# A change to a kernel

A Trainium2 kernel in raw Bass. Each change is traced through the code before it is run; then its result is given, and at the end why.

## The inputs

From the reference program:

~~~python
D_MODEL = 1024
BATCH = 1
SEQ = 512
DEPTH = 2
HEAD_DIM = 64
GROUP_HEADS = 4
GROUP_WIDTH = GROUP_HEADS * HEAD_DIM
N_GROUPS = 4
D_MIX = N_GROUPS * GROUP_WIDTH
NSA_HEADS = GROUP_HEADS
GDN_HEADS = GROUP_HEADS
MLSTM_HEADS = GROUP_HEADS
CMP_STRIDE = 16
CMP_BLOCK = 2 * CMP_STRIDE
CMP_HIDDEN = 256
SLC_BLOCK = 64
N_SLC = 16
N_LOCAL_SLC = 2
WINDOW = 512
Q_BLOCK = 128
FORCE = 1e6
N_BUCKETS = 32
MAX_DISTANCE = 128
SC_WIDTH = 3
GDN_CONV = 4
GDN_CHUNK = 64
MLSTM_CHUNK = 64
D_FF = 2816
N_SUBLAYERS = 3
EPS = 1e-6
D_IN = sum(s for _, s in IN_LAYOUT)
D_MIX_2 = D_MODEL
D_SGU = D_MIX_2 // 2
SGU_GROUPS = 4
SGU_GROUP_DIM = D_SGU // SGU_GROUPS
CHUNK = 128
D_ATTN = D_MIX_2 - D_SGU
N_HEADS = 4
HEAD_DIM_2 = D_ATTN // N_HEADS // 2
V_HEAD_DIM = 2 * HEAD_DIM_2
ROT_DIM = HEAD_DIM_2 // 4
ROPE_THETA = 500000.0
CONV_WIDTH = 3
D_IN_2 = 2 * D_SGU + 3 * D_ATTN
_first_inputs = second_inputs
_narrow_inputs = second_inputs
_drawn_inputs = setup_inputs
def setup_inputs(seed=0):
    out = dict(first_inputs(seed))
    for name, value in second_inputs(seed + 1).items():
        if name != "x":
            out[name + "_2"] = value
    return out
def setup_inputs(seed=0):
    import zlib
    import numpy as np
    out = dict(_drawn_inputs(seed))
    spreads = {}
    factors = {'q_norm_g': 8.0,
     'k_norm_g': 8.0,
     'gdn_norm_g': 8.0,
     'mlstm_norm_g': 8.0,
     'mix_norm_g': 2.828,
     'lambda_q1_2': 4.917,
     'lambda_k1_2': 3.483}
    for name, (base, spread) in spreads.items():
        noise = np.random.default_rng([zlib.crc32(name.encode()), seed]).standard_normal(out[name].shape)
        drawn = base * np.exp(spread * noise) if base else spread * noise
        out[name] = jnp.asarray(drawn.astype(out[name].dtype))
    for name, factor in factors.items():
        out[name] = (out[name] * factor).astype(out[name].dtype)
    return out
~~~

## The kernel

This version passes the check below. Parts that the changes do not touch are left out, as marked.

~~~python
from contextlib import ExitStack
import numpy as np
import concourse.bass as bass
from concourse import mybir
F32 = mybir.dt.float32
F32R = mybir.dt.float32r
I32 = mybir.dt.int32
ALU = mybir.AluOpType
ACT = mybir.ActivationFunctionType
AX = mybir.AxisListType
P = 128
T = 512
TT = T // P
D = 1024
KT = D // P
L = 2
# ... lines 17 to 70 left out
E_CW = E_LIN + 2
# ... lines 72 to 84 left out
PA_Q, PA_KS, PA_KW, PA_KC, PA_VC, PA_VSW, PS, PB_B, PB_C, PB_X = 0, 2, 3, 4, 5, 6, 7, 8, 10, 12
PC_Q, PC_K, PC_V, PC_Z, PD_Q, PD_K, PD_V, PD_O = 14, 16, 18, 20, 22, 24, 26, 28
R_I, R_F, R_AL, R_BE = 32, 64, 68, 96
K_BE, K_GC, K_A, K_M, NCOL = 12, 16, 20, 24, 28
H = 4
HD = 64
NB = 32
NCB = 31
MASKED = -1e30
Y_EARLY = (PA_Q, PA_Q + 1, PB_B, PB_B + 1, PD_O, PD_O + 1)
Y_HIGH = (PA_VSW, PS, PB_X, PB_X + 1, PC_V, PC_V + 1)
NE = len(Y_EARLY)
# ... lines 97 to 102 stand in the diff
              (PC_K, 1.0, 0), (PC_K + 1, 1.0, 0), (PC_Q, 64.0, 1), (PC_Q + 1, 64.0, 1))
NORM_BANK = (4, 4, 4, 4, 0, 1, 6, 7)
SCALE_BANK = (2, 3, 4, 7)
ORDER = (PS, PD_V, PD_V + 1, PD_K, PD_Q, PD_K + 1, PD_Q + 1, PA_KC, PA_VC, PD_O, PD_O + 1,
         PA_Q, PA_Q + 1, PA_KS, PA_KW, PA_VSW, PC_K, PC_K + 1, PC_V, PC_V + 1, PC_Q, PC_Q + 1,
         PB_X, PB_X + 1, PB_C, PB_C + 1, PB_B, PB_B + 1, PC_Z, PC_Z + 1)
# ... lines 109 to 127 left out
    at = {}
# ... lines 129 to 197 left out
    at = {}
# ... lines 199 to 229 left out
X_ID, X_ONE, X_BO, X_CM, X_CMT, X_SA, X_CS, X_SG, X_EPS = 0, P, 2 * P, 3 * P, 4 * P, 5 * P, 5 * P + 4, 5 * P + 32, 5 * P + 33
# ... lines 231 to 244 left out
FIRST_COUNTS = {"w_in0": 704, "w_in1": 704, "w_hi": 88, "w_lo": 88, "w_used": 88, "sil": 4, "g_mul": 4, "g_hi": 44,
# ... lines 246 to 252 left out
    "c_v2": 20, "c_kk": 4, "c_kq": 4, "c_qd": 3, "c_xt": 4, "c_nk": 24, "c_z": 24, "c_zc": 24, "c_xz": 20,
# ... lines 254 to 257 left out
    "a_tc": 32, "a_pv": 32, "a_yv": 20, "y_hi": 8, "y_lo": 8, "x_half": 3, "half_ps": 3, "x_part": 8, "c_zero": 4, "o_used": 6, "sq0": 7,
    "r_in0": 352, "r_in1": 288, "q_sum": 80, "q_hi": 140, "q_lo": 140,
    "q_p": 200, "q_c": 20, "q_v": 160, "q_s": 60, "t_s": 8, "t_hi": 8, "t_lo": 8, "t_d": 2}
SECOND_COUNTS = {"w_in0": 704, "w_in1": 704, "w_hi": 88, "w_lo": 88, "w_used": 88, "sil": 22, "g_mul": 22, "g_hi": 22,
# ... lines 262 to 264 left out
    "o_sq": 4, "o_v": 12, "o_rs": 4, "o_t": 4, "c_kt": 8, "c_v1": 8, "c_vt": 4, "c_a": 4, "c_v2": 8, "c_qd": 8,
# ... lines 266 to 298 left out
def n_o_red(k):
    return 4 * k - 3
def n_o_nrm(k):
    return 4 * k - 2
def n_o_y(k):
    return 4 * ((k - 1) // 2) + (k - 1) % 2 + 3
def n_c_ktc(k):
    return k
# ... lines 307 to 326 stand in the diff
def n_c_egp(k):
    return 2 + k
def n_c_seg(k):
    return 4 + k
def n_c_x0(k):
    return 20 + k
# ... lines 333 to 394 left out
def build(nc, a, out):
    ctx = ExitStack()
    with ctx:
# ... lines 398 to 406 left out
        TB = 4 * T
# ... lines 408 to 455 left out
        pm = place("pm", [P, 2 * FT, T], at=o_g)
# ... lines 457 to 494 left out
        COL = pmv("COL", 33.5, [P, TT, NCOL])
# ... lines 496 to 498 left out
        BG = pmv("BG", 33.84375, [P, TT, H])
        DD = pmv("DD", 33.875, [P, TT, H])
        HR = pmv("HR", 33.90625, [P, TT, H])
# ... lines 502 to 521 left out
        SEG = [htv(f"SEG{h}", h, [P, TT, P]) for h in range(H)]
        ZZ = SEG
        NN = [htv(f"NN{h}", 4 + h, [P, TT, P]) for h in range(H)]
        XX = [pmv(f"XX{h}", PD_Q + h, [P, TT, P]) for h in range(H)]
        PP = [pmv(f"PP{h}", (26, 27, 34, 35)[h], [P, TT, P]) for h in range(H)]
        QK = [pmv(f"QK{h}", 36 + h, [P, TT, P]) for h in range(H)]
        TMP = [pmv(f"TMP{i}", 40 + i, [P, TT, P]) for i in range(2)]
        NK = TMP
        KD = [htv(f"KD{i}", 12 + i, [P, TT, P]) for i in range(2)]
        KB = [htv(f"KB{i}", 14 + i, [P, TT, P]) for i in range(2)]
        VB = [htv(f"VB{i}", 10 + i, [P, TT, P]) for i in range(2)]
        KTM = [htv(f"KTM{i}", 8 + i, [P, TT, P]) for i in range(2)]
        VTM = [pmv(f"VTM{i}", PA_KS + i, [P, TT, P]) for i in range(2)]
        EGP = [pmv(f"EGP{i}", PA_KC + i, [P, T]) for i in range(2)]
        KBT = [pmv(f"KBT{i}", PC_V + i, [P, T]) for i in range(2)]
        UU = VTM
        WW = [pmv(f"WW{i}", PC_K + i, [P, T]) for i in range(2)]
        SSt = place("SSt", [P, 2, 2, P], at=o_misc - 4 * TB)
# ... lines 540 to 560 left out
        YA = pmv("YA", 42, [P, TT, H * HD])
# ... lines 562 to 593 left out
        RT = acc[:, :, :].rearrange("p a b -> p (a b)")
# ... lines 595 to 601 left out
        eps = cst[:, X_EPS:X_EPS + 1]
        eps64 = cst[:, X_E64:X_E64 + 1]
        bank = [ctx.enter_context(nc.psum_tensor(f"bank{i}", [P, 512], F32)) for i in range(8)]
# ... lines 605 to 608 left out
        def bc(ap, shape):
            return ap.broadcast_to(shape)
        S = Names()
        layer_sems = []
        names = {}
        def sem(name, layered=True):
# ... lines 615 to 619 left out
        S.const_in = sem("const_in", False)
        S.x_in = sem("x_in", False)
        S.x_turned = sem("x_turned", False)
        S.x_copied = sem("x_copied", False)
        S.tab_in = sem("tab_in", False)
        S.tab_set = sem("tab_set", False)
        S.bias_ps = sem("bias_ps", False)
        S.bias_sb = sem("bias_sb", False)
        S.bias_out = sem("bias_out", False)
        S.skew_in = sem("skew_in", False)
        S.bm_ps = sem("bm_ps", False)
        S.bm_set = sem("bm_set", False)
        S.cb_set = sem("cb_set", False)
        S.fin = sem("fin", False)
        S.stored = sem("stored", False)
        S.pos_in = sem("pos_in", False)
        S.trig_v = sem("trig_v", False)
        S.trig_a = sem("trig_a", False)
        S.flat = sem("flat", False)
        S.cond = sem("cond", False)
        S.sq0 = sem("sq0")
        S.sq0_used = sem("sq0_used", False)
        S.ada0_done = sem("ada0_done", False)
        S.w_in0 = sem("w_in0")
        S.w_in1 = sem("w_in1")
        S.w_hi = sem("w_hi")
        S.w_lo = sem("w_lo")
        S.w_used = sem("w_used")
        S.sil = sem("sil")
        S.g_mul = sem("g_mul")
        S.g_hi = sem("g_hi")
        S.g_lo = sem("g_lo")
        S.x_new = sem("x_new")
        S.x_mid = sem("x_mid")
        S.x_part = sem("x_part")
        S.r_in0 = sem("r_in0")
        S.r_in1 = sem("r_in1")
        S.r_in = [S.r_in0, S.r_in1]
        S.q_sum = sem("q_sum")
        S.q_hi = sem("q_hi")
        S.q_lo = sem("q_lo")
        S.q_p = sem("q_p")
        S.q_c = sem("q_c")
        S.q_v = sem("q_v")
        S.q_s = sem("q_s")
        S.t_s = sem("t_s")
        S.t_hi = sem("t_hi")
        S.t_lo = sem("t_lo")
        S.t_d = sem("t_d")
        S.c_zero = sem("c_zero")
        S.o_used = sem("o_used")
        S.x_half = sem("x_half")
        S.par_in = sem("par_in", False)
        S.ada_in0 = sem("ada_in0")
        S.ada_in1 = sem("ada_in1")
        S.ada_in2 = sem("ada_in2")
        S.ada_in3 = sem("ada_in3")
        S.ada_sum = sem("ada_sum")
        S.ada_done = sem("ada_done")
        S.mod_set = sem("mod_set")
        S.pool = sem("pool")
        S.sumsq = sem("sumsq")
        S.ms = sem("ms")
        S.ln = sem("ln")
        S.rstd = sem("rstd")
        S.last_sq = sem("last_sq")
        S.half_ps = sem("half_ps")
        S.hf = sem("hf")
        S.h_hi = sem("h_hi")
        S.h_lo = sem("h_lo")
        S.mixc_in0 = sem("mixc_in0")
        S.mixc_in1 = sem("mixc_in1")
        S.mixc_in2 = sem("mixc_in2")
        S.mixc_in3 = sem("mixc_in3")
        S.pm = sem("pm")
        S.cv = sem("cv")
        S.conv_silu = sem("conv_silu")
        S.g_sig = sem("g_sig")
        S.sm_v = sem("sm_v")
        S.sm_a = sem("sm_a")
        S.ar_ps = sem("ar_ps")
        S.colp = sem("colp")
        S.b_pool = sem("b_pool")
        S.b_cv = sem("b_cv")
        S.b_ss = sem("b_ss")
        S.b_rs = sem("b_rs")
        S.n_sq = sem("n_sq")
        S.n_ss = sem("n_ss")
        S.n_rs = sem("n_rs")
        S.n_out = sem("n_out")
        S.d_nmp = sem("d_nmp")
        S.d_nm = sem("d_nm")
        S.d_vt = sem("d_vt")
        S.d_vd = sem("d_vd")
        S.d_one = sem("d_one")
        S.d_s = sem("d_s")
        S.d_wd = sem("d_wd")
        S.d_wt = sem("d_wt")
        S.d_nd = sem("d_nd")
        S.d_post = sem("d_post")
        S.d_sv = sem("d_sv")
        S.o_sq = sem("o_sq")
        S.o_v = sem("o_v")
        S.o_rs = sem("o_rs")
        S.o_t = sem("o_t")
        S.c_kt = sem("c_kt")
        S.c_v1 = sem("c_v1")
        S.c_vt = sem("c_vt")
        S.c_a = sem("c_a")
        S.c_bp = sem("c_bp")
        S.c_gp = sem("c_gp")
        S.c_grp = sem("c_grp")
        S.c_v2 = sem("c_v2")
        S.c_kk = sem("c_kk")
        S.c_kq = sem("c_kq")
        S.c_qd = sem("c_qd")
        S.c_xt = sem("c_xt")
        S.c_nk = sem("c_nk")
        S.c_z = sem("c_z")
        S.c_zc = sem("c_zc")
        S.c_xz = sem("c_xz")
        S.c_xu = sem("c_xu")
        S.c_zp = sem("c_zp")
        S.c_pu = sem("c_pu")
        S.c_u = sem("c_u")
        S.c_uc = sem("c_uc")
        S.c_w = sem("c_w")
        S.c_wc = sem("c_wc")
        S.c_wp = sem("c_wp")
        S.c_vn = sem("c_vn")
        S.c_o = sem("c_o")
        S.c_od = sem("c_od")
        S.c_sp = sem("c_sp")
        S.c_st = sem("c_st")
        S.a_x2 = sem("a_x2")
        S.a_x2h = sem("a_x2h")
        S.a_x2l = sem("a_x2l")
        S.a_v = sem("a_v")
        S.a_v6 = sem("a_v6")
        S.a_yc = sem("a_yc")
        S.a_exp = sem("a_exp")
        S.a_cmp = sem("a_cmp")
        S.a_cv = sem("a_cv")
        S.a_s = sem("a_s")
        S.a_l = sem("a_l")
        S.a_nm = sem("a_nm")
        S.a_e = sem("a_e")
        S.a_t = sem("a_t")
        S.a_tc = sem("a_tc")
        S.a_pv = sem("a_pv")
        S.a_yv = sem("a_yv")
        S.y_hi = sem("y_hi")
        S.y_lo = sem("y_lo")
        S.w_in = [S.w_in0, S.w_in1]
        S.ws_in = S.ada_in0
        S.bs_in = S.ada_in1
        S.ws_set = S.b_pool
# ... lines 777 to 813 left out
        def at(s, n):
            return base[s.num] + n
# ... lines 816 to 968 left out
        def _(act):
# ... lines 970 to 1022 left out
            def group2(f, q):
                act.wait_ge(S.q_sum, of(S.q_sum, f, 4, 0, count(4, 0, q) + 2))
                act.activation(G2[0], sA[:, :, :], ACT.Copy).then_inc(S.q_hi, 1)
            def group3(f, q):
                act.wait_ge(S.q_sum, of(S.q_sum, f, 4, 0, count(4, 0, q) + 4))
                act.activation(G3[0], sB[:, :, :], ACT.Copy).then_inc(S.q_hi, 1)
            def keep_p1(f, q):
                after(f, q, 1)
                act.activation(p1s, P_OUT[1], ACT.Copy).then_inc(S.q_c, 1)
            def g_high(f, q):
                tile = q + 2 - (NC if q >= Q_A else 0)
                act.wait_ge(S.q_v, of(S.q_v, f, 7, 1, n_g(q)))
                act.activation(gHc[:, tile, :], gf[:, :], ACT.Copy).then_inc(S.g_hi, 1)
            def down_high(u, j, half):
# ... lines 1037 to 1039 left out
                act.activation(high, raw[:, 0:KH, :], ACT.Copy).then_inc(S.w_hi, 1)
# ... lines 1041 to 1090 left out
            def ffn(f, sub, ubase, udn, between=None, after=None):
# ... lines 1092 to 1096 left out
                def pair_high(i):
                    act.wait_ge(S.g_mul, at(S.g_mul, 2 * f + i + 1))
                    act.activation(gHc[:, i, :], gf[:, :], ACT.Copy).then_inc(S.g_hi, 1)
# ... lines 1100 to 1135 left out
            def log_exp():
                act.preload_act_table_set("natural_log_exp_and_others")
# ... lines 1138 to 1164 left out
            def inverse_root(dst, src, scale, bias, out):
                act.activation(dst, src, ACT.Ln, bias=bias, scale=scale).then_inc(S.ln, 1)
                logs[0] += 1
                act.wait_ge(S.ln, at(S.ln, logs[0]))
                act.activation(dst, dst, ACT.Exp, scale=-0.5).then_inc(out, 1)
            def inverse_roots(ns):
                for n in ns:
                    act.wait_ge(S.n_ss, at(S.n_ss, n + 1))
                    o = bank[NORM_BANK[n]]
                    act.activation(o[:, :], o[:, :], ACT.Ln, bias=eps64 if HEAD_NORMS[n][2] else eps,
                                   scale=HEAD_NORMS[n][1]).then_inc(S.ln, 1)
                    logs[0] += 1
                act.wait_ge(S.ln, at(S.ln, logs[0]))
                for n in ns:
                    o = bank[NORM_BANK[n]]
                    act.activation(o[:, :], o[:, :], ACT.Exp, scale=-0.5).then_inc(S.n_rs, 1)
            def head_out(n):
                act.wait_ge(S.o_v, at(S.o_v, n_o_red(n + 1)))
                inverse_root(HR[:, :, :], HR[:, :, :], 1.0 / HD, eps, S.o_rs)
            def weights_d(u):
# ... lines 1185 to 1188 left out
                act.activation(WT_[:, u % 2, j * P:(j + 1) * P], WD[:, u % 2, :], ACT.Exp,
                               bias=COL[:, j, K_A + h:K_A + h + 1]).then_inc(S.d_wt, 1)
                if j < TT - 1:
                    act.activation(WT_[:, u % 2, (j + 1) * P:], NM[h][:, (j + 1) * P:], ACT.Exp,
                                   bias=COL[:, j, K_A + h:K_A + h + 1]).then_inc(S.d_wt, 1)
            def softmax_a(n, h):
                i, b = n // 2, n % 2
                if n:
# ... lines 1197 to 1201 left out
                    act.activation(PTR[h][:, 0:w], bank[6 + h % 2][:, 0:w], ACT.Copy).then_inc(S.a_tc, 1)
# ... lines 1203 to 1209 left out
            def step(name, *k):
                r = slice(R_F, R_F + 8)
                if name == "gates":
                    act.activation(sma[r, :], par[r, C_SMA:C_SMA + 1], ACT.Exp).then_inc(S.sm_a, 1)
                    act.wait_ge(S.sm_v, at(S.sm_v, 2))
                    act.activation(smt[r, :], smt[r, :], ACT.Exp, scale=-1.0).then_inc(S.sm_a, 1)
# ... lines 1216 to 1221 left out
                elif name == "d_scales":
                    for h in range(H):
                        act.wait_ge(S.d_nmp, at(S.d_nmp, h + 1))
                        act.activation(NM[h], bank[SCALE_BANK[h]][:, :], ACT.Copy, scale=-1.0).then_inc(S.d_nm, 1)
                elif name == "gate_exps":
                    act.wait_ge(S.sm_v, at(S.sm_v, n_cols(1)))
                    act.activation(EM[:, :, :], COL[:, :, K_M:K_M + 4], ACT.Exp, scale=-1.0).then_inc(S.sm_a, 1)
                    act.activation(EGC[:, :, :], COL[:, :, K_GC:K_GC + 4], ACT.Exp).then_inc(S.sm_a, 1)
                elif name == "blocks":
                    act.wait_ge(S.a_x2, at(S.a_x2, 5 * k[0] + 5))
                    act.activation(X2HL[k[0]][:, :, 0:32], X2[:, :, :], ACT.Copy).then_inc(S.a_x2h, 1)
                elif name == "d":
                    weights_d(*k)
                elif name == "d_gate":
# ... lines 1236 to 1238 left out
                    log_exp()
# ... lines 1240 to 1245 left out
                elif name == "silu":
                    for i in range(k[0], k[0] + 2):
                        act.wait_ge(S.cv, at(S.cv, 4 * (i + 1)))
                        act.activation(pm[:, PC_Q + CONVS[i], :], cv[:, i % 2, :], ACT.Silu).then_inc(S.conv_silu, 1)
                    log_exp()
                elif name == "hid_exp":
                    act.wait_ge(S.a_v, at(S.a_v, n_a_hb(1)))
                    act.activation(HIE[:, :, :], HID[:, :, :], ACT.Exp, scale=-1.0).then_inc(S.a_exp, 1)
                elif name == "keys_norm":
                    act.wait_ge(S.a_cmp, at(S.a_cmp, 5))
                    inverse_root(KCQ[:, :], bank[5][:, 160:192], 1.0 / HD, eps, S.a_exp)
# ... lines 1257 to 1259 left out
                elif name == "c_turn":
                    act.wait_ge(S.a_cmp, at(S.a_cmp, 7))
                    act.activation(PCT[:, :, :], bank[5][:, :].rearrange("p (t c) -> p t c", t=TT), ACT.Copy).then_inc(S.a_exp, 1)
# ... lines 1263 to 1274 left out
            def mix_c():
                for p in range(2):
                    act.wait_ge(S.c_vt, at(S.c_vt, p + 1))
                    act.activation(VTM[p][:, :, :], bank[2 + p][:, :].rearrange("p (t c) -> p t c", t=TT),
                                   ACT.Copy).then_inc(S.c_a, 1)
                for p in range(2):
                    act.wait_ge(S.c_gp, at(S.c_gp, p + 1))
                    act.activation(EGP[p][:, :], bank[6 + p][:, :], ACT.Exp).then_inc(S.c_a, 1)
                for h in range(H):
                    act.wait_ge(S.c_v1, at(S.c_v1, n_c_tmp(h + 1)))
# ... lines 1285 to 1307 stand in the diff
                        act.wait_ge(S.o_v, at(S.o_v, n_o_y(2)))
                        early_high(4)
                    elif k == 3:
                        act.wait_ge(S.o_v, at(S.o_v, n_o_y(4)))
                        early_high(0)
# ... lines 1313 to 1317 left out
                for p in range(2):
                    act.wait_ge(S.c_w, at(S.c_w, p + 1))
                    act.activation(WW[p][:, :], bank[2 + p][:, :], ACT.Copy).then_inc(S.c_wc, 1)
                def out_high(u, tiles=NE):
                    hi(U_OUT + u, (U_OUT + u) // 2 + 1, tiles, u % 2)
                for t in range(TT):
                    act.wait_ge(S.c_o, at(S.c_o, t + 1))
                    act.activation(OD[:, t, :], bank[5 + t % 2][:, 0:H * HD], ACT.Copy).then_inc(S.c_od, 1)
# ... lines 1326 to 1329 left out
                for j in range(2):
                    act.wait_ge(S.o_v, at(S.o_v, n_o_y(5 + j)))
                    act.activation(hH[:, j, :], pm[:, PC_Z + j, :], ACT.Copy).then_inc(S.y_hi, 1)
                out_high(9, KT)
            def early_high(i0):
                for i in (i0, i0 + 1):
                    act.activation(YH[i][:, :], pm[:, Y_EARLY[i], :], ACT.Copy).then_inc(S.y_hi, 1)
# ... lines 1337 to 1346 left out
            for k in range(KT):
                act.wait_ge(S.x_turned, k + 1)
                act.activation(xT[:, k, :], bank[k][:, :], ACT.Copy).then_inc(S.x_copied, 1)
# ... lines 1350 to 1359 left out
            act.activation(BROW[:, 0:512], bank[0][0:H, :], ACT.Copy)
# ... lines 1361 to 1368 left out
            def bias_tables():
                for h in range(H):
                    act.wait_ge(S.bm_ps, h + 1)
                    act.activation(bm[:, h, :], bank[4 + h][:, :], ACT.Copy).then_inc(S.bm_set, 1)
# ... lines 1373 to 1393 left out
            def attend(n):
                b = n % 2
                if 2 <= n < 18:
# ... lines 1397 to 1401 left out
                    act.activation(ADT[b][:, 0:w], bank[4][:, 0:w], ACT.Copy).then_inc(S.s_tsb, 1)
                if n < 16:
                    w = (n % TT + 1) * P
                    act.wait_ge(S.s_neg, at(S.s_neg, n + 1))
                    for m in range(2):
                        act.activation(LG[b][:, m, 0:w], LG[b][:, m, 0:w], ACT.Exp, bias=NX2[:, b, m:m + 1],
                                       scale=HD ** -0.5, accum_out=SM2[:, b, m:m + 1]).then_inc(S.s_exp, 1)
            def y_root(h):
                act.wait_ge(S.o_v, at(S.o_v, 3 * h + 1))
                inverse_root(HR2[:, :, h], HR2[:, :, h], 1.0 / P, eps, S.o_rs)
            def step2(name, *k):
# ... lines 1413 to 1420 left out
                elif name == "v_roots":
                    for g in range(4):
                        act.wait_ge(S.n_ss, at(S.n_ss, g + 1))
                        act.activation(bank[2 + g][:, :], bank[2 + g][:, :], ACT.Ln, bias=eps, scale=1.0 / P).then_inc(S.ln, 1)
                        logs[0] += 1
                    act.wait_ge(S.ln, at(S.ln, logs[0]))
                    for g in range(4):
                        act.activation(bank[2 + g][:, :], bank[2 + g][:, :], ACT.Exp, scale=-0.5).then_inc(S.n_rs, 1)
                elif name == "v_turn":
                    for g in range(4):
                        act.wait_ge(S.vg_t, at(S.vg_t, g + 1))
                        act.activation(VG[g][:, :, :], bank[2 + g][:, :].rearrange("p (t c) -> p t c", t=TT),
                                       ACT.Copy).then_inc(S.vg_sb, 1)
                elif name == "values":
                    h, = k
                    act.wait_ge(S.va_t, at(S.va_t, h + 1))
                    act.activation(VA[h], bank[7][:, :].rearrange("p (t c) -> p t c", t=TT), ACT.Copy).then_inc(S.va_sb, 1)
# ... lines 1438 to 1441 left out
                elif name == "y_split":
                    act.wait_ge(S.o_v, at(S.o_v, 3 * k[0] + 3))
# ... lines 1444 to 1453 left out
            def y_high(i):
                act.activation(YH2[i], pm[:, Y2_TILES[i], :], ACT.Copy).then_inc(S.y_hi, 1)
# ... lines 1456 to 1458 left out
            def out_high(m):
                act.wait_ge(S.w_in[m % 2], at(S.w_in[m % 2], 16 * ((V_OUT + m) // 2 + 1)))
                act.wait_ge(S.w_used, at(S.w_used, V_OUT + OUT2_FREED[m]))
                act.activation(W3[OUT2_W[m]][0][:, 0:KT, :], wR[m % 2][:, 0:KT, :], ACT.Copy).then_inc(S.w_hi, 1)
# ... lines 1463 to 1465 left out
            def mixers2():
# ... lines 1467 to 1479 left out
                act.wait_ge(S.o_v, at(S.o_v, 12))
# ... lines 1481 to 1484 left out
            def up2(ubase, next_tiles):
                def last_tap(i, half, b):
                    tile = i + FT * half
                    act.activation(xn[:, half, :], bank[b][:, :], ACT.Identity, bias=par[:, bass.ds(E_CB + tile, 1)],
                                   scale=par[:, bass.ds(E_CW + 3 * tile + 2, 1)]).then_inc(S.f_tap, 1)
# ... lines 1490 to 1531 left out
            for t in range(TT):
                act.wait_ge(S.x_turned, KT + TT + t + 1)
                act.activation(xin[:, t, D // 2:D], bank[LAST_BANK[t][1]][:, :], ACT.Identity,
                               scale=RT[:, t:t + 1]).then_inc(S.x_copied, 1)
        @block.vector
        def _(dve):
# ... lines 1538 to 1911 left out
            def head_reduce(n, oq):
                dve.wait_ge(S.o_sq, at(S.o_sq, n + 1))
                dve.tensor_reduce(HR[:, :, :], oq[:, :, :].rearrange("p t (h d) -> p t h d", h=H), AX.X,
                                  ALU.add).then_inc(S.o_v, 1)
            def head_scale(n, od):
                dve.wait_ge(S.o_rs, at(S.o_rs, n + 1))
                o = od[:, :, :].rearrange("p t (h d) -> p (t h) d", h=H)
                dve.tensor_tensor(o, o, bc(HR[:, :, :].rearrange("p t h -> p (t h)").unsqueeze(2), [P, TT * H, HD]),
                                  ALU.mult).then_inc(S.o_v, 1)
            def head_tiles(n, gain, tile):
                for j in range(2):
                    dve.wait_ge(S.o_t, at(S.o_t, 2 * n + j + 1))
                    y = pm[:, tile + j, :]
                    dve.scalar_tensor_tensor(y, bank[2 + j][:, :], col(gain), y, ALU.mult, ALU.mult).then_inc(S.o_v, 1)
            def numden(h):
# ... lines 1927 to 1937 left out
                dve.tensor_tensor(ODD[:, :, h * HD:(h + 1) * HD], nd[:, :, 0:HD],
                                  bc(DD[:, :, 1:2], [P, TT, HD]), ALU.mult).then_inc(S.d_post, 1)
# ... lines 1940 to 1958 left out
            def combine(i):
# ... lines 1960 to 1965 left out
                dve.tensor_tensor(c, c, COL[:, i, 0:12].rearrange("p (h b) -> p b h", b=3)[:, 1:3, :], ALU.mult).then_inc(S.a_yv, 1)
# ... lines 1967 to 1995 left out
            def step(name, *k):
# ... lines 1997 to 2021 left out
                elif name == "columns":
                    dve.wait_ge(S.colp, at(S.colp, 1))
                    dve.tensor_copy(COL[:, :, :], bank[6][:, 0:TT * NCOL].rearrange("p (t c) -> p t c", t=TT)).then_inc(S.sm_v, 1)
                elif name == "gate_exps":
# ... lines 2026 to 2028 left out
                    dve.tensor_tensor(BG[:, :, :], COL[:, :, K_BE:K_BE + 4], EGC[:, :, :], ALU.mult).then_inc(S.sm_v, 1)
# ... lines 2030 to 2050 left out
                elif name == "conv":
                    i, d = k
                    j = CONVS[i]
                    if d == 0:
                        dve.wait_ge(S.pm, at(S.pm, landed(PC_Q + j)))
# ... lines 2056 to 2083 left out
            def mixers_in():
# ... lines 2085 to 2105 left out
                dve.tensor_reduce(HR[:, 0, :], YQ[:, :, :], AX.X, ALU.add).then_inc(S.o_v, 1)
            def mix_c():
                v4 = lambda b: bank[b][:, :].rearrange("p (t c) -> p t c", t=TT)
                for p in range(2):
                    dve.wait_ge(S.c_kt, at(S.c_kt, p + 1))
                    dve.tensor_copy(KTM[p][:, :, :], v4(p)).then_inc(S.c_v1, 1)
                for p in range(2):
                    dve.wait_ge(S.c_bp, at(S.c_bp, p + 1))
                    dve.wait_ge(S.c_vt, at(S.c_vt, 2))
                    dve.tensor_tensor(KBT[p][:, :], pm[:, PC_K + p, :], bank[4 + p][:, :], ALU.mult).then_inc(S.c_v1, 1)
# ... lines 2116 to 2155 stand in the diff
                        if not last:
                            dve.wait_ge(S.c_xz, at(S.c_xz, u + 1))
                            dve.tensor_tensor(XX[h][:, :, :], XX[h][:, :, :], v4(4 + h % 2), ALU.subtract).then_inc(S.c_xu, 1)
                        dve.wait_ge(S.c_zp, at(S.c_zp, u + 1))
                        if last:
                            r, c = slice(0, HD), slice(HD, P)
                            dve.tensor_scalar(PP[h][r, :, c], v4(6 + h % 2)[r, :, c], -1.0, None, ALU.mult).then_inc(S.c_pu, 1)
                        else:
                            dve.tensor_tensor(PP[h][:, :, :], PP[h][:, :, :], v4(6 + h % 2), ALU.subtract).then_inc(S.c_pu, 1)
                def early_low(i0):
                    for n in range(2):
                        i = i0 + n
                        dve.wait_ge(S.y_hi, at(S.y_hi, (3, 5, 1)[i0 // 2] + n))
                        dve.tensor_tensor(YL[i][:, :], pm[:, Y_EARLY[i], :], YH[i][:, :].bitcast(F32), ALU.subtract).then_inc(S.y_lo, 1)
# ... lines 2170 to 2175 stand in the diff
                                              ALU.mult).then_inc(S.o_v, 1)
                        dve.wait_ge(S.b_rs, at(S.b_rs, 1))
                        for j in range(2):
                            y = pm[:, PB_B + j, :]
                            dve.scalar_tensor_tensor(y, y, col(C_MIXB + j), bank[5][:, :], ALU.mult, ALU.mult).then_inc(S.n_out, 1)
# ... lines 2181 to 2188 left out
                for p in range(2):
                    dve.wait_ge(S.c_u, at(S.c_u, p + 1))
                    dve.tensor_copy(UU[p][:, :, :], v4(p)).then_inc(S.c_uc, 1)
# ... lines 2192 to 2205 left out
                def state(t):
# ... lines 2207 to 2210 left out
                    else:
                        dve.wait_ge(S.c_qd, at(S.c_qd, 3))
                    for h in range(H):
                        r = slice(h % 2 * HD, (h % 2 + 1) * HD)
                        new, old = (SSt[r, (t + n) % 2, h // 2, r] for n in (1, 0))
                        if t:
                            dve.scalar_tensor_tensor(new, old, EGP[h // 2][r, (t + 1) * P - 1:(t + 1) * P],
# ... lines 2218 to 2408 left out
            def y_reduce(h):
                dve.wait_ge(S.o_sq, at(S.o_sq, h + 1))
                dve.tensor_reduce(HR2[:, :, h], YDQ[:, :, h * P:(h + 1) * P], AX.X, ALU.add).then_inc(S.o_v, 1)
            def y_scale(h):
                dve.wait_ge(S.o_rs, at(S.o_rs, h + 1))
                o = YD[:, :, h * P:(h + 1) * P]
                dve.tensor_tensor(o, o, bc(HR2[:, :, h:h + 1], [P, TT, P]), ALU.mult).then_inc(S.o_v, 1)
            def y_out(h):
                dve.wait_ge(S.o_t, at(S.o_t, h + 1))
                dve.tensor_scalar(pm[:, QY + h, :], bank[7][:, :], col(E_SUB), col(E_LIN + 1), ALU.mult,
                                  ALU.mult).then_inc(S.o_v, 1)
# ... lines 2420 to 2431 left out
            def step2(name, *k):
# ... lines 2433 to 2445 left out
                elif name == "v_bias":
                    dve.wait_ge(S.bs_in, at(S.bs_in, 16))
                    for g in range(4):
                        dve.wait_ge(S.mixed, at(S.mixed, g + 1))
                        dve.tensor_tensor(pm[:, QV + g, :].rearrange("p (t c) -> p t c", t=TT),
                                          bank[2 + g][:, :].rearrange("p (t c) -> p t c", t=TT),
                                          bc(BS[:, g:g + 1, :], [P, TT, P]), ALU.add).then_inc(S.mix_b, 1)
# ... lines 2453 to 2566 left out
        def _(pool):
# ... lines 2568 to 2589 left out
            def mixers_in():
# ... lines 2591 to 2613 left out
                    pool.tensor_tensor(y, y, pm[:, PB_X + j, :], ALU.mult).then_inc(S.b_pool, 1)
                    pool.wait_ge(S.b_pool, at(S.b_pool, n_b_y(j + 1)))
                    pool.tensor_tensor(pm[:, PB_C + j, :], y, y, ALU.mult).then_inc(S.b_pool, 1)
                pool.wait_ge(S.a_yc, at(S.a_yc, 4))
                pool.tensor_tensor(YQ[:, :, :], YA[:, :, :], YA[:, :, :], ALU.mult).then_inc(S.o_sq, 1)
            def head_out(n, ready, count):
# ... lines 2620 to 2640 stand in the diff
                for h in range(H):
                    pool.wait_ge(S.c_pu, at(S.c_pu, 17 + h))
# ... lines 2643 to 2648 stand in the diff
                for n in range(32):
                    c = 31 - n
                    mm = pool.tensor_copy(cb[:, :, :, n], sk[:, c:c + 8 * TT - 7:8, :, 0])
                mm.then_inc(S.cb_set, 1)
            def ffn(f, n, ubase, udn, between=None):
                def sums(q, i):
# ... lines 2655 to 2712 left out
            def layer2(l):
                square_sum(-KT, 0)
                pool.wait_ge(S.ws_in, at(S.ws_in, 16))
                pool.tensor_tensor(WS[:, :, :], WS[:, :, :], bc(tri.unsqueeze(1), [P, 4, P]), ALU.mult).then_inc(S.ws_set, 1)
# ... lines 2717 to 2738 left out
        def _(pe):
# ... lines 2740 to 2838 left out
                def half(o, w, k0, start):
                    wh, wl = w
                    for k in range(TT):
                        r = k0 + k
                        pe.matmul(o, wh[:, k, :], hH[:, r, :], start=start and k == 0, stop=False)
                        pe.matmul(o, wl[:, k, :], hH[:, r, :], start=False, stop=False)
                        mm = pe.matmul(o, wh[:, k, :], hL[:, r, :], start=False, stop=not start and k == TT - 1)
                    return mm
# ... lines 2847 to 3008 left out
            def turn_tiles(b, src, sem):
                for t in range(TT):
                    mm = pe.transpose(bank[b][:, t * P:(t + 1) * P], src(t), ident)
                mm.then_inc(sem, 1)
            def head_out(n, src=None, b=2):
                pe.wait_ge(S.o_v, at(S.o_v, n_o_nrm(n + 1)))
                for j in range(2):
                    turn_tiles(b + j, lambda t: (src or OD)[:, t, j * P:(j + 1) * P], S.o_t)
            def half(h):
                return slice(h % 2 * HD, (h % 2 + 1) * HD)
# ... lines 3019 to 3058 left out
            def attention_a(n, h):
# ... lines 3060 to 3063 left out
                if n < 2 * TT and h % 2 == 0:
                    if u == 0:
                        pe.wait_ge(S.n_out, at(S.n_out, 4))
                        pe.wait_ge(S.o_v, at(S.o_v, n_o_y(2)))
# ... lines 3068 to 3189 left out
            def mix_c():
                pe.wait_ge(S.conv_silu, at(S.conv_silu, 4))
                pe.wait_ge(S.a_l, at(S.a_l, 8 * H))
                for p in range(2):
                    turn_tiles(2 + p, lambda t: pm[:, PC_V + p, t * P:(t + 1) * P], S.c_vt)
                pe.wait_ge(S.n_out, at(S.n_out, 6))
                for p in range(2):
                    turn_tiles(p, lambda t: pm[:, PC_K + p, t * P:(t + 1) * P], S.c_kt)
                pe.wait_ge(S.a_yv, at(S.a_yv, n_a_y(TT - 1)))
                pe.wait_ge(S.a_yc, at(S.a_yc, 3))
                for p in range(2):
                    r = R_BE + 2 * p
                    for e in range(2):
                        mm = pe.matmul(bank[4 + p][half(e), :], bc(ident[:, r + e:r + e + 1], [P, HD]), pm[:, PS, :],
# ... lines 3204 to 3206 left out
                for p in range(2):
                    r = R_AL + 2 * p
                    for e in range(2):
                        mm = pe.matmul(bank[6 + p][half(e), :], bc(ident[:, r + e:r + e + 1], [P, HD]), pm[:, PS, :],
                                       start=True, stop=True)
                    mm.then_inc(S.c_gp, 1)
                pe.wait_ge(S.c_v1, at(S.c_v1, n_c_ktc(2)))
                pe.wait_ge(S.c_a, at(S.c_a, n_c_vtc(2)))
                for h in range(H):
                    pe.matmul(bank[h][:, :], bc(ident[:, R_AL + h:R_AL + h + 1], [P, P]), pm[:, PS, :], start=True,
# ... lines 3217 to 3240 stand in the diff
                    return slice(t * P + HD, (t + 1) * P)
                def square(k, h, last):
                    u = 4 * k + h - 4
# ... lines 3244 to 3249 stand in the diff
                        pe.wait_ge(S.n_out, at(S.n_out, len(HEAD_NORMS) + 2))
                    if last:
                        for t in range(TT):
                            mm = pe.matmul(bank[6 + h % 2][half(0), corner(t)], ZZ[h][half(1), t, half(0)], PP[h][half(1), t, half(1)],
                                           start=True, stop=True)
                    else:
                        for t in range(TT):
                            for e in range(2):
                                mm = pe.matmul(bank[4 + h % 2][half(e), block64(t, e)], PP[h][half(e), t, half(e)],
                                               ZZ[h][half(e), t, half(e)], start=True, stop=True)
                        mm.then_inc(S.c_xz, 1)
                        for t in range(TT):
                            for e in range(2):
                                mm = pe.matmul(bank[6 + h % 2][half(e), block64(t, e)], ZZ[h][half(e), t, half(e)],
                                               PP[h][half(e), t, half(e)], start=True, stop=True)
                    mm.then_inc(S.c_zp, 1)
# ... lines 3266 to 3271 stand in the diff
                            if last:
                                mm = pe.matmul(bank[h][half(1), block64(t, 0)], NK[h % 2][half(0), t, half(1)],
                                               XX[h][half(0), t, half(0)], start=True, stop=True)
                            else:
                                for e in range(2):
                                    mm = pe.matmul(bank[h][half(e), block64(t, e)], NK[h % 2][half(e), t, half(e)],
                                                   XX[h][half(e), t, half(e)], start=True, stop=True)
# ... lines 3279 to 3285 left out
                pe.wait_ge(S.o_v, at(S.o_v, n_o_nrm(2)))
                for j in range(2):
                    turn_tiles(A_BANK[j], lambda t: YA[:, t, j * P:(j + 1) * P], S.o_t)
# ... lines 3289 to 3338 left out
            def mix_c_scan():
                pe.wait_ge(S.c_pu, at(S.c_pu, 24))
                pe.wait_ge(S.c_zero, at(S.c_zero, H))
                pe.wait_ge(S.c_v1, at(S.c_v1, n_c_kb(H)))
                pe.wait_ge(S.c_v1, at(S.c_v1, n_c_vb(H)))
# ... lines 3344 to 3358 left out
                pe.wait_ge(S.c_qd, at(S.c_qd, 2))
                pe.wait_ge(S.c_v2, at(S.c_v2, n_c_kd(H)))
# ... lines 3361 to 3442 left out
            def y_turn(h):
# ... lines 3444 to 3446 left out
                elif h >= 2:
                    pe.wait_ge(S.o_v, at(S.o_v, 3 * (h - 1) + 3))
                pe.wait_ge(S.o_v, at(S.o_v, 3 * h + 2))
                turn_tiles(7, lambda t: YD[:, t, h * P:(h + 1) * P], S.o_t)
            def step2(name, *k):
# ... lines 3452 to 3469 left out
                elif name == "rope":
# ... lines 3471 to 3477 left out
                    if c >= 6:
                        pe.wait_ge(S.o_v, at(S.o_v, 3))
# ... lines 3480 to 3672 left out
def layout(inputs):
# ... lines 3674 to 3706 left out
    cols = lambda v: v.reshape(L, -1, P).transpose(0, 2, 1)
# ... lines 3708 to 3743 left out
~~~

## The check

Each version is built for the chip and then run in the instruction-level simulator with its race detector on. The run must end, and the outputs must be finite and agree with the reference within bounds. A version can fail by a data race, a semaphore race, a deadlock, NaN or inf, wrong values, a read of memory that it has not written, or a refusal by the build. The simulator fills memory that was never written with NaN and refuses most reads of bytes that still belong to an earlier tile. The race detector takes semaphore waits and drains, with what follows from them, as order. Queue order serves between TensorE's matmuls and transposes, except in the row-tile case below; on another engine it does not order a compute instruction's write after an earlier compute instruction's read, whatever the distance. It also counts as data races, when nothing orders them, two engines on one PSUM bank and 32-partition quadrant, reads included; two matmuls from different row tiles of one tiling mode into one bank and quadrant; and two Pool instructions in which different Q7 cores both read or both write the same 16 partitions, the cores being counted from each operand's start partition. A wait on an engine's compute instruction covers its earlier compute instructions. Most reads of SBUF or PSUM bytes last written under another tensor's name are refused, padding included.

## Change 1, to the kernel above

~~~diff
--- before.py
+++ after.py
@@ -97,6 +97,8 @@
 K_EARLY = (0, 1, 2, 3, 6, 7)
 K_LATE = (4, 5)
 A_BANK = (4, 6)
+TURN_BANK = (0, 1, 4, 5)
+KQ_BANK = (6, 7, 2, 3)
 PARTS = {"turned": (0, 6), "first_state": (6, 12), "u1": (12, 15), "s1": (15, 18), "u2": (18, 21), "s2": (21, 24),
          "u3": (24, 30), "last": (30, 42), "normed": (42, 48)}
 HEAD_NORMS = ((PA_Q, 1.0, 1), (PA_Q + 1, 1.0, 1), (PA_KS, 1.0 / HD, 0), (PA_KW, 1.0 / HD, 0),
@@ -307,20 +309,20 @@
 def n_c_kbt(k):
     return 2 + k
 def n_c_kb(k):
-    return 3 + 2 * k
+    return (5, 9, 13, 15)[k - 1]
 def n_c_vb(k):
-    return 4 + 2 * k
+    return (6, 11, 14, 16)[k - 1]
 def n_c_tmp(k):
-    return 12 + k
+    return (7, 8, 10, 12)[k - 1]
+def n_c_nn(k):
+    return (1, 2, 7, 8)[k - 1]
+def n_c_n0(k):
+    return (3, 5, 9, 11)[k - 1]
+def n_c_p0(k):
+    return (4, 6, 10, 12)[k - 1]
+def n_c_qk(k):
+    return 11 + 2 * k
 def n_c_kd(k):
-    return 3 * k - 2
-def n_c_nn(k):
-    return 3 * k - 1
-def n_c_qk(k):
-    return 3 * k
-def n_c_n0(k):
-    return 11 + 2 * k
-def n_c_p0(k):
     return 12 + 2 * k
 def n_c_vtc(k):
     return k
@@ -1285,23 +1287,29 @@
                     for t in range(TT):
                         act.activation(SEG[h][:, t, :], TMP[h % 2][:, t, :], ACT.Exp,
                                        bias=NGC[:, t, h:h + 1]).then_inc(S.c_a, 1)
-                for h in range(H):
-                    act.wait_ge(S.c_xt, at(S.c_xt, h + 1))
-                    act.activation(XX[h][:, :, :], bank[h][:, :].rearrange("p (t c) -> p t c", t=TT),
-                                   ACT.Copy).then_inc(S.c_a, 1)
+                act.wait_ge(S.o_v, at(S.o_v, n_o_red(2)))
+                inverse_root(HR[:, 0:1, :], HR[:, 0:1, :], 1.0 / (2 * P), eps, S.o_rs)
+                act.wait_ge(S.o_rs, at(S.o_rs, 2))
+                for t in range(TT):
+                    mm = act.activation(YA[:, t, :], YA[:, t, :], ACT.Copy, scale=HR[:, 0, t:t + 1])
+                mm.then_inc(S.o_v, 1)
                 act.wait_ge(S.pm, at(S.pm, N_IN))
                 for j in range(2):
                     act.activation(pm[:, PC_Z + j, :], pm[:, PC_Z + j, :], ACT.Silu)
-                log_exp()
-                act.wait_ge(S.o_v, at(S.o_v, n_o_red(2)))
-                inverse_root(HR[:, 0:1, :], HR[:, 0:1, :], 1.0 / (2 * P), eps, S.o_rs)
+                for h in range(H):
+                    act.wait_ge(S.c_xt, at(S.c_xt, h + 1))
+                    act.activation(XX[h][:, :, :], bank[TURN_BANK[h]][:, :].rearrange("p (t c) -> p t c", t=TT),
+                                   ACT.Copy).then_inc(S.c_a, 1)
                 for k in range(1, 7):
                     for h in range(H):
                         act.wait_ge(S.c_z, at(S.c_z, 4 * k + h - 3))
+                        if k == 1:
+                            act.wait_ge(S.c_v2, at(S.c_v2, n_c_kd(h + 1)))
                         r, c = (slice(HD, P), slice(0, HD)) if k == 6 else (slice(0, P), slice(0, P))
                         act.activation(ZZ[h][r, :, c], bank[h][r, :].rearrange("p (t c) -> p t c", t=TT)[:, :, c],
                                        ACT.Copy).then_inc(S.c_zc, 1)
                     if k == 1:
+                        log_exp()
                         act.wait_ge(S.b_ss, at(S.b_ss, 1))
                         inverse_root(bank[5][:, :], bank[5][:, :], 1.0 / (2 * P), eps, S.b_rs)
                     elif k == 2:
@@ -2116,40 +2124,55 @@
                 dve.wait_ge(S.sm_v, at(S.sm_v, n_bg(1)))
                 dve.wait_ge(S.c_v1, at(S.c_v1, n_c_ktc(2)))
                 dve.wait_ge(S.c_a, at(S.c_a, n_c_vtc(2)))
-                for p in range(2):
-                    for half in range(2):
-                        h = 2 * p + half
-                        f = slice(half * HD, (half + 1) * HD)
-                        dve.tensor_tensor(KB[p][:, :, f], KTM[p][:, :, f], bc(BG[:, :, h:h + 1], [P, TT, HD]),
-                                          ALU.mult).then_inc(S.c_v1, 1)
-                        dve.tensor_tensor(VB[p][:, :, f], VTM[p][:, :, f],
-                                          bc(COL[:, :, K_BE + h:K_BE + h + 1], [P, TT, HD]), ALU.mult).then_inc(S.c_v1, 1)
-                for h in range(H):
+                def cols(h):
+                    return slice(h % 2 * HD, (h % 2 + 1) * HD)
+                def scaled_k(h):
+                    dve.tensor_tensor(KB[h // 2][:, :, cols(h)], KTM[h // 2][:, :, cols(h)], bc(BG[:, :, h:h + 1], [P, TT, HD]),
+                                      ALU.mult).then_inc(S.c_v1, 1)
+                def scaled_v(h):
+                    dve.tensor_tensor(VB[h // 2][:, :, cols(h)], VTM[h // 2][:, :, cols(h)],
+                                      bc(COL[:, :, K_BE + h:K_BE + h + 1], [P, TT, HD]), ALU.mult).then_inc(S.c_v1, 1)
+                def masked(h):
                     dve.wait_ge(S.c_grp, at(S.c_grp, h + 1))
                     if h >= 2:
                         dve.wait_ge(S.c_a, at(S.c_a, n_c_seg(TT * (h - 1))))
                     dve.tensor_tensor(TMP[h % 2][:, :, :], v4(h), bc(causalT.unsqueeze(1), [P, TT, P]),
                                       ALU.add).then_inc(S.c_v1, 1)
-                for h in range(H):
-                    p, f = h // 2, slice(h % 2 * HD, (h % 2 + 1) * HD)
+                def keys(h):
                     dve.wait_ge(S.c_a, at(S.c_a, n_c_seg(TT * (h + 1))))
-                    dve.tensor_tensor(KD[p][:, :, f], KTM[p][:, :, f], bc(SEG[h][:, :, P - 1:P], [P, TT, HD]),
-                                      ALU.mult).then_inc(S.c_v2, 1)
                     dve.wait_ge(S.c_kk, at(S.c_kk, h + 1))
                     dve.tensor_tensor(NN[h][:, :, :], v4(4 + h % 2), SEG[h][:, :, :], ALU.mult).then_inc(S.c_v2, 1)
-                    dve.wait_ge(S.c_kq, at(S.c_kq, h + 1))
-                    dve.tensor_tensor(QK[h][:, :, :], v4(6 + h % 2), SEG[h][:, :, :], ALU.mult).then_inc(S.c_v2, 1)
-                dve.wait_ge(S.mixc_in0, at(S.mixc_in0, 16))
-                for h in range(H):
+                def first_inverse(h):
                     dve.wait_ge(S.c_v2, at(S.c_v2, n_c_nn(h + 1)))
                     dve.tensor_tensor(PP[h][:, :, :], NN[h][:, :, :], bc(LM[:, 0, :].unsqueeze(1), [P, TT, P]),
                                       ALU.mult).then_inc(S.c_v2, 1)
                     dve.wait_ge(S.c_v2, at(S.c_v2, n_c_n0(h + 1)))
                     dve.scalar_tensor_tensor(PP[h][:, :, :], PP[h][:, :, :], -1.0, bc(ident.unsqueeze(1), [P, TT, P]),
                                              ALU.mult, ALU.add).then_inc(S.c_v2, 1)
-                dve.wait_ge(S.o_rs, at(S.o_rs, 2))
-                dve.tensor_tensor(YA[:, :, :], YA[:, :, :], bc(HR[:, 0, :].unsqueeze(2), [P, TT, H * HD]),
-                                  ALU.mult).then_inc(S.o_v, 1)
+                def queries(h):
+                    dve.wait_ge(S.c_kq, at(S.c_kq, h + 1))
+                    dve.tensor_tensor(QK[h][:, :, :], v4(KQ_BANK[h]), SEG[h][:, :, :], ALU.mult).then_inc(S.c_v2, 1)
+                def decayed_k(h):
+                    dve.tensor_tensor(KD[h // 2][:, :, cols(h)], KTM[h // 2][:, :, cols(h)], bc(SEG[h][:, :, P - 1:P], [P, TT, HD]),
+                                      ALU.mult).then_inc(S.c_v2, 1)
+                scaled_k(0)
+                scaled_v(0)
+                masked(0)
+                masked(1)
+                scaled_k(1)
+                masked(2)
+                scaled_v(1)
+                masked(3)
+                for p in range(2):
+                    for h in (2 * p, 2 * p + 1):
+                        keys(h)
+                    if p == 0:
+                        dve.wait_ge(S.mixc_in0, at(S.mixc_in0, 16))
+                    for h in (2 * p, 2 * p + 1):
+                        first_inverse(h)
+                for h in range(H):
+                    queries(h)
+                    decayed_k(h)
                 def level(k, last=False):
                     for h in range(H):
                         u = 4 * k + h - 4
@@ -2170,6 +2193,9 @@
                 for k in range(1, 7):
                     level(k, k == 6)
                     if k == 1:
+                        for h in (2, 3):
+                            scaled_k(h)
+                            scaled_v(h)
                         for j in range(2):
                             dve.wait_ge(S.o_t, at(S.o_t, 2 + j + 1))
                             dve.tensor_scalar(pm[:, PA_Q + j, :], bank[A_BANK[j]][:, :], col(C_MIXA + j), None,
@@ -2620,21 +2646,16 @@
                 pool.wait_ge(ready, at(ready, count))
                 pool.tensor_tensor(OQ[:, :, :], OD[:, :, :], OD[:, :, :], ALU.mult).then_inc(S.o_sq, 1)
             def mix_c():
-                pool.wait_ge(S.c_a, at(S.c_a, n_c_egp(2)))
-                pool.wait_ge(S.c_kq, at(S.c_kq, H))
-                for p in range(2):
-                    y = pm[:, PC_Q + p, :]
-                    pool.tensor_tensor(y, y, EGP[p][:, :], ALU.mult).then_inc(S.c_qd, 1)
-                pool.memset(SSt[:, :, :, :], 0.0).then_inc(S.c_qd, 1)
                 def level(k):
                     for h in range(H):
                         u = 4 * k + h - 4
                         if u >= 2:
                             pool.wait_ge(S.c_z, at(S.c_z, u - 1))
+                        else:
+                            pool.wait_ge(S.c_v2, at(S.c_v2, n_c_p0(2 * h + 2)))
                         pool.tensor_tensor(NK[h % 2][:, :, :], NN[h][:, :, :],
                                            bc(LM[:, k:k + 1, :], [P, TT, P]), ALU.mult).then_inc(S.c_nk, 1)
                 pool.wait_ge(S.c_a, at(S.c_a, n_c_seg(TT * H)))
-                pool.wait_ge(S.c_v2, at(S.c_v2, n_c_nn(H)))
                 for k in range(1, 7):
                     level(k)
                 pool.wait_ge(S.c_nk, at(S.c_nk, 24))
@@ -2643,6 +2664,12 @@
                     if h:
                         pool.wait_ge(S.c_zero, at(S.c_zero, h))
                     pool.memset(PP[h][HD:P, :, 0:HD], 0.0).then_inc(S.c_zero, 1)
+                pool.wait_ge(S.c_a, at(S.c_a, n_c_egp(2)))
+                pool.wait_ge(S.c_kq, at(S.c_kq, H))
+                for p in range(2):
+                    y = pm[:, PC_Q + p, :]
+                    pool.tensor_tensor(y, y, EGP[p][:, :], ALU.mult).then_inc(S.c_qd, 1)
+                pool.memset(SSt[:, :, :, :], 0.0).then_inc(S.c_qd, 1)
             def compressed_bias():
                 pool.wait_ge(S.skew_in, 32)
                 sk = CSKEW[:, :, :].rearrange("p h (c s) -> p c h s", s=16)
@@ -3217,24 +3244,27 @@
                               stop=True).then_inc(S.c_grp, 1)
                 pe.wait_ge(S.c_v1, at(S.c_v1, n_c_kbt(2)))
                 pe.wait_ge(S.c_a, at(S.c_a, n_c_egp(2)))
-                for p in range(2):
-                    for b, r, sem in ((4, KBT[p][:, :], S.c_kk), (6, pm[:, PC_Q + p, :], S.c_kq)):
-                        if p:
-                            pe.wait_ge(S.c_v2, at(S.c_v2, n_c_nn(2) if b == 4 else n_c_qk(2)))
-                        for t in range(TT):
-                            for e in range(2):
-                                mm = pe.matmul(bank[b + e][:, t * P:(t + 1) * P],
-                                               pm[half(e), PC_K + p, t * P:(t + 1) * P], r[half(e), t * P:(t + 1) * P],
-                                               start=True, stop=True)
-                                if t == TT - 1:
-                                    mm.then_inc(sem, 1)
-                for h in range(H):
+                def by_key(p, b0, r, sem):
+                    for t in range(TT):
+                        for e in range(2):
+                            mm = pe.matmul(bank[b0 + e][:, t * P:(t + 1) * P],
+                                           pm[half(e), PC_K + p, t * P:(t + 1) * P], r[half(e), t * P:(t + 1) * P],
+                                           start=True, stop=True)
+                            if t == TT - 1:
+                                mm.then_inc(sem, 1)
+                def turn_first(h):
                     pe.wait_ge(S.c_v2, at(S.c_v2, n_c_p0(h + 1)))
-                    pe.wait_ge(S.c_v1, at(S.c_v1, n_c_tmp(H)))
-                    turn_tiles(h, lambda t: PP[h][:, t, :], S.c_xt)
-                pe.wait_ge(S.c_a, at(S.c_a, n_c_x0(H)))
-                pe.wait_ge(S.c_v2, at(S.c_v2, n_c_nn(H)))
-                pe.wait_ge(S.c_v2, at(S.c_v2, n_c_qk(H)))
+                    turn_tiles(TURN_BANK[h], lambda t: PP[h][:, t, :], S.c_xt)
+                by_key(0, 4, KBT[0][:, :], S.c_kk)
+                by_key(0, KQ_BANK[0], pm[:, PC_Q, :], S.c_kq)
+                pe.wait_ge(S.c_v1, at(S.c_v1, n_c_tmp(H)))
+                pe.wait_ge(S.c_v2, at(S.c_v2, n_c_nn(2)))
+                by_key(1, 4, KBT[1][:, :], S.c_kk)
+                turn_first(0)
+                turn_first(1)
+                turn_first(2)
+                turn_first(3)
+                by_key(1, KQ_BANK[2], pm[:, PC_Q + 1, :], S.c_kq)
                 def block64(t, e):
                     return slice(t * P + e * HD, t * P + (e + 1) * HD)
                 def corner(t):
@@ -3244,6 +3274,9 @@
                     pe.wait_ge(S.c_zc, at(S.c_zc, u + 1))
                     if later(k - 1) or h >= 2:
                         pe.wait_ge(S.c_pu, at(S.c_pu, u - 1))
+                    if k == 1 and h < 2:
+                        pe.wait_ge(S.c_a, at(S.c_a, n_c_x0(h + 3)))
+                        pe.wait_ge(S.c_v2, at(S.c_v2, n_c_qk(h + 1)))
                     if k == 2 and h == 0:
                         pe.wait_ge(S.o_v, at(S.o_v, n_o_y(4)))
                     if k == 2 and h == 1:
@@ -3266,6 +3299,10 @@
                 def level(k, last=False):
                     for h in range(H):
                         pe.wait_ge(S.c_nk, at(S.c_nk, 4 * k + h - 3))
+                        if k == 1:
+                            pe.wait_ge(S.c_a, at(S.c_a, n_c_x0(h + 1)))
+                            if h >= 2:
+                                pe.wait_ge(S.c_v2, at(S.c_v2, n_c_qk(h + 1)))
                         if later(k - 1):
                             pe.wait_ge(S.c_xu, at(S.c_xu, 4 * k + h - 7))
                         for t in range(TT):
~~~

### Trace

1. Hunks in order.
- H1: new `TURN_BANK = (0, 1, 4, 5)`, `KQ_BANK = (6, 7, 2, 3)`.
- H2: new counts for `c_v1` (kb, vb, tmp) and `c_v2` (nn, n0, p0, qk, kd).
- H3 (ACT): `inverse_root(HR)` earlier; the `YA` scaling moves to ACT and increments `o_v`; `XX` copies come after the Silu and read `TURN_BANK`; the k=1 `ZZ` copies wait on `n_c_kd`; `log_exp()` moves to k==1.
- H4 (DVE): reorder into `scaled_k/v`, `masked`, `keys`, `first_inverse`, `queries`, `decayed_k`; the `YA` scaling and its `o_rs` wait are removed.
- H5 (DVE): `scaled_k/v` for h=2,3 after level 1.
- H6 (Pool): the `PC_Q` decay and `SSt` memset block is removed; `n_c_nn(H)` wait replaced by `n_c_p0(2h+2)` for u<2.
- H7 (Pool): that block re-added at the end.
- H8 (PE): `by_key`, `turn_first`, new banks; four waits removed (`n_c_x0(H)`, `n_c_nn(H)`, `n_c_qk(H)`, `n_c_qk(2)`).
- H9, H10 (PE): waits at k==1 in `square` and `level`.

2. Counts on `c_v1`. KTM 1,2; KBT 3,4; k0=5, v0=6, m0=7, m1=8, k1=9, m2=10, v1=11, m3=12, then k2=13, v2=14, k3=15, v3=16. This gives kb (5,9,13,15), vb (6,11,14,16), tmp (7,8,10,12), as in H2. `mix_c_scan` waits for 15 and 16.

3. Counts on `c_v2`. keys 0,1 = 1,2; first_inverse(0) = 3,4; (1) = 5,6; keys 2,3 = 7,8; 9,10; 11,12; then queries/decayed 13,14 up to 19,20. nn, n0, p0 match; qk(1)=13, kd(1)=14, kd(4)=20, total 20 as in `FIRST_COUNTS`. `c_a` order stays VTM 1-2, EGP 3-4, SEG 5-20, XX 21-24.

4. Deadlock? PE order: kk0 (banks 4,5), kq0 (6,7), wait c_v1≥12 and c_v2≥2, kk1 (4,5), turns waiting c_v2≥4,6,10,12, kq1 (2,3). DVE reaches c_v2=12 with `c_kk` 1..4, SEG counts and the `mixc_in0` load; `queries(2)` needs c_kq=3 from kq1, which follows turn 3, which needs 12 only. PE level 1 needs XX (c_xt from the turns) and qk(3)=17, qk(4)=19, all reachable. ACT's kd waits need DVE and, through `queries`, PE's kq0 and kq1, which come before level 1 on PE. Pool's final block waits on c_kq=4, long met. ACT's `n_o_red(2)=5` comes from the reduce at the end of DVE `mixers_in`, ahead of DVE `mix_c`. No cycle in the printed lines.

5. PSUM banks 0,1. Written by the `c_grp` matmuls, read by `masked(0/1)` (7, 8). `turn_first(0)` follows the PE wait c_v1≥12. ACT reads them (XX0, XX1); level-1 matmuls into `bank[h]` wait `n_c_x0(h+1)`. Closed by those two waits.

6. Banks 4,5. kk0 after c_v1≥4 (KBT reads done). keys(0/1) read; kk1 waits nn(2)=2. keys(2/3) read at 7, 8; turn 2 into bank 4 waits 10, turn 3 into bank 5 waits 12, both covering. XX2, XX3 read them; `square(1,0/1)` waits x0(3)=23, x0(4)=24. In `by_key` the two row halves go to `b0+e`, different banks; kk1 into bank 4 uses half 0 as kk0 did, and each turn waits on a DVE read that waited on the matmul. Ordered.

7. Banks 6,7 and 2,3. kq0 after `n_c_egp(2)`; queries(0/1) read; `square` waits qk(1)=13, qk(2)=15. kq1 into 2,3 follows c_v1≥12 (masked 2,3) and `n_c_vtc(2)`; level-1 h=2,3 waits 17, 19 before overwriting. All pairs have a wait.

8. `ZZ = SEG`. The k=1 copy into `ZZ[h]` waits kd(h+1), the last DVE reader of `SEG[h]`, covering queries and keys before it.

9. `NK = TMP`. Pool waits `n_c_seg(16)`, so ACT's reads of TMP are done. u=0 waits p0(2)=6, u=1 waits p0(4)=12, covering NN0..NN3 for u=2,3 as well. Those waits also cover LM, loaded before DVE's `mixc_in0` wait. Closed.

10. `PC_Q` decay on Pool now sits last, behind c_kq≥4. Readers wait c_qd≥2 (PE scan) and ≥3 (DVE state). `SSt` is zeroed later than before, which cannot expose it to an earlier user.

11. `scaled_k/v(2,3)`. They read `KTM[1]` (ht 9) and `VTM[1]`, write `KB[1]`, `VB[1]`. `UU = VTM` is written later on DVE after `c_u`, which PE raises after waiting c_v1≥16, so the write follows the read by semaphore.

12. ACT scaling of `YA`. `HR[:,0:1,:]` is read as scale after `o_rs ≥ 2`, a wait on ACT's own Exp. `HR[:, 0, t:t+1]` is [P,1], t=0..3 with H=TT=4, and `YA[:, t, :]` pairs with HR entry t exactly as the removed broadcast did. Pool's read of YA (YQ) precedes the reduce (o_v=5), assuming the omitted wait before that reduce, unchanged. YA's writers precede Pool's `a_yc ≥ 4`. Only t=3 increments; a wait on it covers the earlier three. Operands are SBUF fp32; a pointer scale on Copy is ordinary ACTIVATE usage. Copy is in every table set; the log/exp set is active after the SEG exps, and H3 reloads it after the Silu before the k==1 root.

13. `o_v` now has two incrementers: can a wait be met by different increments? Sequence: 1 red, 2 nrm, 3,4 y, 5 red(2) on DVE, 6 now ACT, 7,8 DVE (PA_Q). ACT's increment follows its wait o_v≥5, which a count of DVE increments alone satisfies, since ACT's lies after it. DVE's 7 waits `o_t ≥ 3`, from PE turns that wait o_v≥6. So 5 < 6 < 7 is forced, and earlier waits at 1..5 cannot be filled by ACT's increment. Wait 6 cannot be met by DVE's. The order is total.

14. Removed DVE wait `o_rs ≥ 2`. It also ordered later DVE writes of HR after ACT's root. The next `head_reduce` comes after DVE's `o_t ≥ 3` wait, which follows o_v=6 and thus ACT's last HR read. Closed transitively.

15. Aliases. `XX[h]` lies on `PD_Q+h` (22..25), `PP` on 26, 27, 34, 35; PP0 is now written earlier, after keys(1), which already follows PE `mix_c` and its `a_l`, `a_yv` waits, as well as all earlier DVE work. The last users of slots 26, 27, 34, 35 are left out. `KD` (ht 12,13) is written later than before, `KB`/`VB` no earlier. KBT overwriting `PC_V` is unchanged.

16. The Silu on `PC_Z` carries no increment, as before; the following XX copies increment `c_a` and cover it, and DVE's consumer is far behind waits on later ACT work. The `PC_K` reads of kq1 finish (c_kq, then PE order to `c_w`) before `WW` overwrites those slots.

17. Position of the YA turns into banks 4, 6 (`A_BANK`) relative to level 1 is partly left out; their o_v≥6 wait and the DVE reader order are unchanged, and banks 4, 6 are released by XX2 and queries(0) before `square(1,0)`.

18. Weighing. Counts agree, every reassigned bank has a covering wait, and no cycle appears. The riskiest new access is the transpose of PP2 into bank 4 between keys(2) and `square(1,0)`, closed by `n_c_p0(3)=10` and `n_c_x0(h + 3)`; next is the shared `o_v`, closed by PE's `n_o_nrm(2)` wait. The version is expected to pass, with residual risk in the omitted lines.

Verdict before the run: it passes the check (chance of passing: 77 in 100).

### Result

The version failed with a data race.

~~~text
RaceCondition: Serialization hazard (Pool instruction with Q7 core 0 writing SBUF partitions 64-79 then Pool instruction with Q7 core 4 writing SBUF partitions 64-79): the earlier instruction is Pool instruction #107 and engine Pool is only synchronized with Pool instructions through #106 when the current instruction issues; two Q7 cores both reading, or both writing, the same 16 SBUF partitions at the same time can corrupt data and hang the Pool engine (seen on trn2 hardware). Make the Pool engine wait for the earlier instruction's completion before it issues the current one.
Earlier instruction:
I-12069 :  PL Memset wait:S[c_zero]>=3 out=[dt.float32@PP3_169_set+32768:[[512, 64], [128, 4], [1, 64]]] mode=Const constant=0  update:S[c_zero]++1
Current instruction:
I-12072 :  PL TensorTensor wait:S[c_kq]>=4 out=[dt.float32@pm_80_set+7168:[[22528, 128], [1, 512]]] in=[dt.float32@pm_80_set+7168:[[22528, 128], [1, 512]], dt.float32@EGP0_186_set:[[512, 128], [1, 512]]] op=AluOpType.mult  update:S[c_qd]++1
~~~

## Trying a fix

The message pairs two Pool instructions: the `PP3` memset, issued after `c_zero` >= 3, and the first `PC_Q` product, issued after `c_kq` >= 4. Cores count from each operand's start partition. The memset starts at partition 64, so its core 0 writes 64-79; the product starts at 0, so its core 4 writes 64-79. Inside the zeroing loop each memset waits for the one before, which covers Pool through #106 only. Hunk H7 puts the product behind the loop, and neither of its waits, on `c_a` and `c_kq`, counts the fourth `c_zero` increment. The repair here is to make Pool wait for `c_zero` = H before the first product. One wait after the loop keeps the block in its new place. The second product and the `SSt` memset also start at 0, so they need no more.

~~~diff
--- before.py
+++ after.py
@@ -2665,4 +2665,5 @@
                         pool.wait_ge(S.c_zero, at(S.c_zero, h))
                     pool.memset(PP[h][HD:P, :, 0:HD], 0.0).then_inc(S.c_zero, 1)
+                pool.wait_ge(S.c_zero, at(S.c_zero, H))
                 pool.wait_ge(S.c_a, at(S.c_a, n_c_egp(2)))
                 pool.wait_ge(S.c_kq, at(S.c_kq, H))
~~~

The new wait covers all four memsets before a product issues. It counts increments that Pool has already queued, so it adds no cycle, and H is the total of 4 that `FIRST_COUNTS` gives for `c_zero`; no increment is added. The remaining risk is a later fault that this one hid, likely around the late `SSt` zeroing or the scan, whose readers nevertheless wait on `c_qd`. A pass is likely. Chance of passing: 87 in 100.

The patched version passed the check.

The run confirms the cause and the wait for `c_zero` = H; the patched version was not run on a chip. It cures the fault with a real order between the two Pool instructions and keeps the decay block in its new place. It gives up only the overlap of the last memset with the first `PC_Q` product.

## Why change 1 failed

The check's rule on Q7 cores decides: two Pool instructions in which different cores both read or both write the same 16 partitions need a semaphore wait or a drain to order them, and sharing partitions suffices, even when the tensors differ. Before the change the block opened Pool's `mix_c`; `pool.wait_ge(S.c_nk, at(S.c_nk, 24))`, which counts later Pool instructions and so covers the block, stood between it and the memsets.

The message says the overlap can corrupt data and hang Pool on trn2. The Trainium skill, "GPSIMD Engine Reference", confirms that consecutive Pool instructions do not order the cores; the message marks the harm as seen on trn2 hardware, and this version was not run on a chip.

The trace in hindsight. Step 10 missed the pair. Its words "`PC_Q` decay on Pool now sits last, behind c_kq≥4" are true, but it checked the readers on other engines and did not look at the new Pool neighbour. Step 4 touched the block only for deadlock ("waits on c_kq=4, long met"); a wait long met orders nothing recent. Passing over the pair amounts to assuming that Pool queue order, or different tensors, make it safe.

The second Pool hunk prints what was needed: a memset over `HD:P`, a product over all 128 partitions behind it, and an `if h:` wait between the memsets, a hint that Pool-to-Pool order is made here with a semaphore. Step 18 therefore ranked bank 4 and `o_v` as riskiest and missed this pair. The `c_v1` and `c_v2` counts of steps 2 and 3 recount correctly.

To carry over. When a Pool instruction is moved, compare its operands' start partitions with those of the Pool instructions now in front of it and behind it. Where they differ (64 against 0) and both write, or both read, overlapping partitions, look for an order between the two, even if the tensors differ: a Pool wait that covers the earlier one's completion, directly or through a later instruction, or a drain.
